# A change to a kernel

A Trainium2 kernel in Tile. Each change is traced through the code before it is run; then its result is given, and at the end why.

## The inputs

From the reference program:

~~~python
D_MODEL = 1024
BATCH = 1
SEQ = 512
DEPTH = 1
GRID_W = 64
CTX_LEN = 256
DN_HEADS = 4
DN_DK = 128
DN_DV = 128
DN_QK = DN_HEADS * DN_DK
DN_WIDTH = DN_HEADS * DN_DV
DN_CONV_DIM = 2 * DN_QK + DN_WIDTH
SHORT_CONV = 7
CHUNK = 64
CF_CH = 512
CF_K = 31
D_MIX = DN_WIDTH + CF_CH
OFF_Z = DN_CONV_DIM
OFF_BA = OFF_Z + DN_WIDTH
OFF_CF = OFF_BA + 4 * DN_HEADS
D_IN = OFF_CF + 2 * CF_CH
N_EXPERTS = 64
TOP_K = 6
N_GROUPS = 8
TOPK_GROUPS = 4
D_EXPERT = 256
D_SHARED = 256
ROUTED_SCALE = 2.5
MOE_BLOCK = 128
EPS = 1e-6
DEPTH_2 = 2
HEAD_DIM = 64
D_MIX_2 = D_MODEL
N_GH = 4
GROUP_W = N_GH * HEAD_DIM
IDX_HEADS = 8
IDX_DIM = 64
TOPK_MAX = 256
RET_THETA = 10000.0
GLA_DK = HEAD_DIM // 2
GLA_RANK = 16
GLA_TAU = 16.0
DIFF_DK = HEAD_DIM // 2
ROPE_THETA = 500000.0
ROPE_FRAC = 4
D_FF = 4 * D_MODEL
Q_BLOCK = 128
NEG_INF = -1e30
IN_COLS = sum(IN_SPLITS)
_drawn_inputs = setup_inputs
def setup_inputs(seed=0):
    out = dict(first_inputs(seed))
    for name, value in second_inputs(seed + 1).items():
        if name != "x":
            out[name + "_2"] = value
    return out
def setup_inputs(seed=0):
    import zlib
    import numpy as np
    out = dict(_drawn_inputs(seed))
    spreads = {}
    factors = {'c_ctx': 3.892,
     'dn_norm_g': 2.672,
     'cf_ln_g': 2.974,
     'cf_ln_b': 3.465,
     'attn_pre_g_2': 2.794,
     'attn_post_g_2': 5.723,
     'mlp_pre_g_2': 5.631,
     'mlp_post_g_2': 5.83,
     'gla_ba_2': 5.307,
     'lam_q1_2': 5.341,
     'lam_k1_2': 4.022,
     'lam_q2_2': 8.0,
     'lam_k2_2': 6.051,
     'head_norm_g_2': 5.362}
    for name, (base, spread) in spreads.items():
        noise = np.random.default_rng([zlib.crc32(name.encode()), seed]).standard_normal(out[name].shape)
        drawn = base * np.exp(spread * noise) if base else spread * noise
        out[name] = jnp.asarray(drawn.astype(out[name].dtype))
    for name, factor in factors.items():
        out[name] = (out[name] * factor).astype(out[name].dtype)
    return out
~~~

## The kernel

This version passes the check below. Parts that the changes do not touch are left out, as marked.

~~~python
import math
from contextlib import ExitStack
import numpy as np
import concourse.bass as bass
import concourse.tile as tile
from concourse import mybir
F32 = mybir.dt.float32
F32R = mybir.dt.float32r
BF = mybir.dt.bfloat16
I32 = mybir.dt.int32
U32 = mybir.dt.uint32
AF = mybir.ActivationFunctionType
OP = mybir.AluOpType
# ... lines 14 to 16 left out
P = 128
T = 512
NT = 4
D = 1024
# ... lines 21 to 23 left out
NE = 64
CAP = 128
BIG = 1.0e6
# ... lines 27 to 32 left out
FIRST = 2
TWICE = (2, 3)
# ... lines 35 to 37 left out
RINGB = 1
# ... lines 39 to 41 left out
CAPS = (128, 128, 96, 80, 72, 64, 56, 48, 48, 40, 40, 32, 32, 24, 24, 16)
# ... lines 43 to 45 left out
def _consts():
    c = {}
    r = np.arange(P)
    ch, pos = r // 64, r % 64
    same = ch[:, None] == ch[None, :]
# ... lines 51 to 129 left out
    at = np.cumsum((0,) + cuts)
# ... lines 131 to 171 left out
class Kern:
    def __init__(self, tc, ins, outs):
        self.tc, self.nc, self.I, self.O = tc, tc.nc, ins, outs
# ... lines 175 to 179 left out
        self.behind, self.held = [], []
    def pool(self, name, bufs=1, space=None, es=None, side=None):
# ... lines 182 to 195 left out
        return self.psum.tile(list(shape), dt, tag=tag, name="ps_" + tag, bufs=self.banks[tag])
# ... lines 197 to 202 left out
        self.psum = self.pool("psum", space=PSUM, es=self.pses)
# ... lines 204 to 217 left out
        self.at = {}
# ... lines 219 to 232 left out
    def C(self, name):
        return self.at[name]
# ... lines 235 to 250 left out
    def split(self, hi, lo, src, eng=None):
# ... lines 252 to 254 left out
        raw = (pool or self.ring).tile([P, KD * RING_W], F32, tag="raw", name="raw")
# ... lines 256 to 273 left out
    def mm3(self, out, wh, wl, xh, xl, first, last):
        mm = self.nc.tensor.matmul
        i = mm(out, wh, xh, start=first, stop=False)
        if self.behind:
            self.tc.add_manual_dep(self.behind.pop().ins, i.ins.name, mybir.DependencyInfo(mybir.DependencyClass.NoSync, mybir.DependencyReason.DATA), reason="order")
# ... lines 279 to 300 left out
        nc.vector.tensor_scalar(b, v.bitcast(I32), 1, None, op0=OP.logical_shift_right)
# ... lines 302 to 321 left out
    def on_rows(self, pool, col):
        dst = pool.tile([P, D], F32, name="cb")
# ... lines 324 to 329 left out
    def first_mods(self, es, a1, a2, ct):
# ... lines 331 to 333 left out
        scr = [self.hl.tile([P, D], F32, tag="wl", name="mdt") for _ in range(2)]
# ... lines 335 to 340 left out
        for j, raw in zip(range(8), raws):
# ... lines 342 to 366 left out
    def stats(self, x, n, pool, tag):
# ... lines 368 to 382 left out
        nc.vector.tensor_scalar(v, p, 1.0 / D, EPS, op0=OP.mult, op1=OP.add)
# ... lines 384 to 387 left out
    def mod_tile(self, k, x, A, B, rb, dst, n, pool, tp=None):
# ... lines 389 to 412 left out
    def block1_mix(self):
        nc, I = self.nc, self.I
# ... lines 415 to 426 left out
        self.ring = self.pool("ring", bufs=2, es=esr, side="right")
# ... lines 428 to 455 left out
        def chunk(c0, n, cuts=(P, P)):
            v = self.load_w(w_in, c0, n)
            o, parts = 0, []
            for m in cuts:
                wh, wl = (self.hl.tile([P, KD * P], F32R, tag=x, name=x)[:, :KD * m].rearrange("p (k n) -> p k n", k=KD) for x in ("wh", "wl"))
                self.split(wh, wl, v[:, :, o:o + m], nc.gpsimd)
                parts.append((wh, wl))
# ... lines 463 to 465 left out
        def mods(pool, n=2):
            i = done[0]
            done[0] += n
            raw = pool.tile([P, n * D], F32, tag="raw" if n == 2 else "rawm", name="rawm", bufs=1 if n == 1 else None)
            nc.sync.dma_start(raw, I["w_mod"][:, D * (16 + i):D * (16 + i + n)])
# ... lines 471 to 479 left out
        for act, nt, dst in ((hc, 2, self.bac), (hx, 4, self.bax)):
# ... lines 481 to 497 left out
        for p in range(2):
            R = self.preps([(Sc, t, d, self.kcc, self.vcc, None, (work[0][d], pair[0][d]), "c0%d" % d) for d, t in ((0, p), (1, 1 - p))])
# ... lines 500 to 513 left out
        for j in range(2):
            for mm, w in enumerate(chunk(2064 + j * 256, 256)):
                nc.scalar.copy(self.cfy[:, 2 * j + mm], tile_p(w, 0))
            mods(self.ring)
            for _ in range(3):
                mods(rm, 1)
        for j in range(2):
# ... lines 521 to 524 left out
            mods(self.ring)
            for _ in range(3):
                mods(rm, 1)
        for j in range(2):
            for mm, w in enumerate(chunk(1536 + j * 256, 256)):
                nc.scalar.activation(self.zs[:, 2 * j + mm], tile_p(w, 0), AF.Silu)
            mods(self.ring)
            for _ in range(3):
# ... lines 533 to 535 left out
        work.append(self.delta_work(1, esr, "right"))
# ... lines 537 to 542 left out
        R = {}
        hd = [[[], []] for _ in range(2)]
        for zs in ((0, 1), (2, 3)):
            got = self.preps([(Sx, t, d, self.kc, self.vcm, self.qc, (work[z % 2][d], pair[z if z < 2 else 2 * (z - 2)][d]), "c%d%d" % (z % 2, d))
                              for z in zs for d, t in ((0, z), (1, 3 - z))])
            R.update({z: got[2 * j:2 * j + 2] for j, z in enumerate(zs)})
# ... lines 549 to 575 left out
            ps = [self.ps(tag=n) for n in ("c00", "c01", "c10", "c11")]
# ... lines 577 to 591 left out
    def delta_scalars(self, pool, nt, ba, kc, qc, tag, work):
        nc = self.nc
        t_ = lambda n, *shp, dt=F32: pool.tile([P] + list(shp), dt, name=tag + n)
        bav = ba.rearrange("p t (d x h) -> p t d x h", d=2, x=2)
        zz = t_("zz", nt, 2, 2, 4)
# ... lines 597 to 601 left out
        e, u, l, w = (t_(k, n) for k in ("e", "u", "l", "w"))
# ... lines 603 to 614 left out
        sp = l.rearrange("p (t d x h) -> p t d x h", t=nt, d=2, x=2)
        lnb, g = t_("lnb", nt, 8), t_("g", nt, 8)
        for d in range(2):
            c = slice(d * 4, d * 4 + 4)
            nc.vector.tensor_scalar(lnb[:, :, c], sp[:, :, d, 0], -1.0, None, op0=OP.mult)
            nc.vector.tensor_mul(g[:, :, c], sp[:, :, d, 1], bcm(self.nega[:, c], nt))
        def lnr(src, m):
            p = self.ps((P, nt, 4))
            for h in range(4):
                sq = work.tile([P, 4, P], F32, tag="vb" if h % 2 else "kb", name="sq").rearrange("p b c -> p (b c)")[:, :nt * P]
                nc.scalar.activation(sq, src[:, h], AF.Square)
                for t in range(nt):
                    nc.tensor.matmul(p[:, t, h:h + 1], sq[:, t * P:(t + 1) * P], self.ones1, start=True, stop=True)
            o = t_(m, nt, 4)
# ... lines 629 to 635 left out
        for t in range(nt):
            for d in range(2):
                c = slice(d * 4, d * 4 + 4)
                nc.tensor.matmul(gp[:, 0, t, c], self.C("tri%d" % d), g[:, t, c], start=True, stop=True)
            nc.tensor.matmul(gp[:, 1, t, :], self.C("same"), g[:, t, :], start=True, stop=True)
            for i in range(2):
                nc.tensor.matmul(gl[:, i, t, :], self.C("half%d" % i), g[:, t, :], start=True, stop=True)
        gc, gt = t_("gc", nt, 8), t_("gt", nt, 8)
        nc.vector.tensor_copy(gc, gp[:, 0])
        nc.vector.tensor_sub(gt, gp[:, 1], gc)
        r["gle"] = t_("gle", 2, nt, 8)
        nc.scalar.activation(r["gle"], gl, AF.Exp)
        lk8, nb, rb, sw, sk = (t_(k, nt, 8) for k in ("lk8", "nb", "rb", "sw", "sk"))
# ... lines 649 to 655 left out
        sb = t_("sb", nt, 8)
# ... lines 657 to 660 left out
        if qc is not None:
            lq = lnr(qc, "lq")
            rq = t_("rq", nt, 8)
# ... lines 664 to 669 left out
    def prep(self, S, t, d, kc, vc, qc, pools, stream):
# ... lines 671 to 678 left out
        e4 = bcm(self.C("estack"), 4)
        mm = nc.tensor.matmul
        def decays(key, mask, tag=None):
# ... lines 682 to 684 left out
            mm(p, self.C("same"), f(e), start=True, stop=False)
# ... lines 686 to 712 left out
        R = {}
# ... lines 714 to 736 left out
        off = lambda dst, name: diag(dst, lambda o, hs: nc.gpsimd.tensor_mul(o, n[hs], bcm(self.C(name)[hs], 4)))
        n4 = w_("n4", "erow")
        nc.gpsimd.tensor_mul(n4, n, bcm(self.C("b4"), 4))
# ... lines 740 to 743 left out
        for _ in range(2):
# ... lines 745 to 764 left out
        R["w"] = dp.tile([P, 4, P], F32, tag="wt", name="wt")
# ... lines 766 to 769 left out
    def preps(self, args):
        gens = [self.prep(*a) for a in args]
        out = [next(g) for g in gens]
        for g in gens:
            for _ in g:
                pass
        return out
    def step(self, S, R, st, d, t, i, first, last, o=None, o_first=False):
# ... lines 778 to 811 left out
    def delta_work(self, i, es, side=None):
        out = []
        for d in range(2):
# ... lines 815 to 818 left out
            out.append((dw, L))
# ... lines 820 to 822 left out
    def delta_consts(self, db):
# ... lines 824 to 831 left out
        for m, n in ((self.mstrict, "mstrict"), (self.mincl, "mincl")):
            for d in range(2):
                nc.gpsimd.tensor_copy(m[:, d], bcm(self.C(n)[:, d * 64:d * 64 + 64], 4))
        f = lambda a: a.rearrange("p d h i -> p d (h i)")
        self.mstrict, self.mincl = f(self.mstrict), f(self.mincl)
    def conformer(self, pool):
        nc = self.nc
        ys = []
        for t in range(4):
            src = self.cfy[:, t]
            y = pool.tile([P, T], F32, tag="cfc%d" % t, name="cfc")
            w = lambda j: self.V("cf_dw_w", (15 + j) * 4 + t)
            nc.vector.tensor_scalar(y, src, w(0), self.V("cf_dw_b", t), op0=OP.mult, op1=OP.add)
            for j in range(1, 8):
                m = T - 64 * j
                nc.vector.scalar_tensor_tensor(y[:, :m], src[:, 64 * j:], w(j), y[:, :m], op0=OP.mult, op1=OP.add)
                nc.vector.scalar_tensor_tensor(y[:, 64 * j:], src[:, :m], w(-j), y[:, 64 * j:], op0=OP.mult, op1=OP.add)
            ys.append(y)
# ... lines 850 to 904 left out
    def rms(self, xk, pool, n=KD, d=D, tag="rm", w=T):
# ... lines 906 to 909 left out
    def route(self, logits, R):
        nc, I = self.nc, self.I
# ... lines 912 to 922 left out
        nc.vector.tensor_reduce(m1, g(sel), axis=AX.X, op=OP.max)
        nc.vector.tensor_tensor(g(a), g(sel), bcl(m1, E8), op=OP.is_equal)
        nc.vector.tensor_reduce(c, g(a), axis=AX.X, op=OP.add)
        nc.vector.scalar_tensor_tensor(f(b), f(a), NEG, f(sel), op0=OP.mult, op1=OP.add)
        nc.vector.tensor_reduce(m2, g(b), axis=AX.X, op=OP.max)
# ... lines 928 to 939 left out
        nc.vector.tensor_mul(fx(y), fx(y), bcm(self.C("lower8"), NT))
        nc.vector.tensor_add(x, x, y)
        k = t3("rk", NT, G)
        nc.vector.tensor_reduce(k, x, axis=AX.X, op=OP.add)
# ... lines 944 to 954 left out
        W = sc
        nc.vector.tensor_mul(W, sc, S)
        ws = t3("rws", NT)
        nc.vector.tensor_reduce(ws, W, axis=AX.X, op=OP.add)
        nc.vector.reciprocal(ws, ws)
        nc.vector.tensor_scalar(ws, ws, 2.5, None, op0=OP.mult)
        nc.vector.tensor_mul(W, W, bcl(ws, NE))
# ... lines 962 to 967 left out
        pos, x4, y4 = b, fx(x), fx(y)
        nc.vector.scalar_tensor_tensor(pos, pp, 1.0, S, op0=OP.add, op1=OP.mult)
        nc.vector.tensor_scalar(pos, pos, -1.0, None, op0=OP.add)
        cp = self.ps((P, NE), tag="y")
        for t in range(NT):
            nc.tensor.matmul(cp, self.onesb, Sb[:, t], start=t == 0, stop=t == NT - 1)
# ... lines 974 to 976 left out
        c64 = lambda n: self.C(n)[:NE, :NE]
        cnt, keyc = t3("rcnt", 1)[:NE], t3("rkeyc", 1)[:NE]
        key, more, same, perm = (x4[:NE, q] for q in range(4))
        nc.vector.tensor_copy(cnt, cc[:NE, 0:1])
        nc.vector.tensor_add(key, cp[:NE], self.C("bias")[:NE])
        nc.vector.tensor_add(keyc, cnt, self.C("biasc")[:NE])
        nc.vector.tensor_scalar(same, key, keyc, None, op0=OP.is_equal)
        nc.vector.tensor_scalar(more, key, keyc, None, op0=OP.is_lt)
        nc.vector.tensor_mul(same, same, c64("before"))
# ... lines 986 to 989 left out
        cp = self.ps((P, 3, NE), tag="y")
        nc.tensor.matmul(cp[:, 0], self.C("pidx")[:NE].to_broadcast([NE, P]), perm, start=True, stop=True)
        nc.tensor.matmul(cp[:, 1], cnt.to_broadcast([NE, P]), perm, start=True, stop=True)
        nc.vector.tensor_copy(R["eid"], cp[:, 0])
        nc.vector.tensor_copy(R["eidi"], cp[0:1, 0])
        cc = self.ps((P, 8), tag="y")
        nc.tensor.matmul(cc[:NE, 0:1], perm, cnt, start=True, stop=True)
        for src, dst in ((pos, R["pos"]), (W, R["W"])):
            p = self.ps((P, NT, P), tag="tp")
            for t in range(NT):
                nc.tensor.transpose(p[:NE, t], src[:, t], self.ident)
# ... lines 1001 to 1006 left out
        def blocks(dst, cnt, cap, tmp):
            nc.vector.tensor_tensor(dst, cnt, cap, op=OP.is_gt)
            for q in range(1, -(-(T - CAPS[-1]) // CAP)):
                nc.vector.scalar_tensor_tensor(tmp, cap, float(CAP * q), cnt, op0=OP.add, op1=OP.is_lt)
                nc.vector.tensor_add(dst, dst, tmp)
        nb, tmp, nbc, cr = y4[:, 0], y4[:, 1], t3("rnbc", 1), t3("rcx", 1)
        blocks(nb, cp[:, 1], self.C("caps"), tmp)
        nc.vector.tensor_copy(cr[:NE], cc[:NE, 0:1])
        blocks(nbc[:NE], cr[:NE], self.C("capc")[:NE], tmp[:NE, 0:1])
        nc.tensor.matmul(cp[:, 2], nbc[:NE].to_broadcast([NE, P]), c64("before"), start=True, stop=True)
        nc.vector.tensor_copy(R["start"], cp[:, 2])
        nc.vector.tensor_add(R["end"], R["start"], nb)
        nc.vector.tensor_reduce(R["nov"], nb, axis=AX.X, op=OP.add)
        aux = R["aux"]
        nc.gpsimd.tensor_copy(aux[:, :, :, 0], self.C("pidx").unsqueeze(2).to_broadcast([P, NT, NE]))
        for t in range(NT):
            nc.gpsimd.memset(aux[:, t, :, 1], float(t))
        nc.gpsimd.memset(aux[:, :, :, 2], 1.0)
        self.parts(aux[:, :, :, 3:6], R["W"], a)
        es.close()
    def parts(self, dst, W, tmp):
        nc = self.nc
        d = lambda q: dst[:, :, :, q] if len(dst.shape) == 4 else dst[:, :, q]
        nc.vector.tensor_copy(d(0), W)
        nc.vector.tensor_sub(tmp, W, d(0))
        nc.vector.tensor_copy(d(1), tmp)
        nc.vector.tensor_sub(tmp, tmp, d(1))
        nc.vector.tensor_copy(d(2), tmp)
    def slots(self, pos, aux, n, cap, pool, tag, bufs):
        nc = self.nc
        p = self.ps((P, n, 6), tag="sl")
        for j in range(n):
            oh = pool.tile([P, NT, CAP], BF, tag="oneh", name="oneh", bufs=3)[:, :, :cap]
            nc.vector.tensor_tensor(oh, bcm(self.C("iota128")[:, :cap], NT), bcl(pos(j), cap), op=OP.is_equal)
# ... lines 1041 to 1058 stand in the diff
            if isinstance(ring, list):
                ring.append(ring.pop(0))
            raw = (ring[-1] if isinstance(ring, list) else ring).tile([P, KD * RING_W], F32, tag="raw", name="raw")
            self.loaded = (eng or self.nc.sync).dma_start(raw[:, :2048], w[:, 2048 * i:2048 * i + 2048])
            out.append(raw[:, :2048].rearrange("p (k n) -> p k n", k=k))
        return out[1:] + out[:1]
    def gather(self, src):
        xg = self.xgs[self.nxg % len(self.xgs)][:src.shape[0]]
        self.nxg += 1
# ... lines 1068 to 1074 stand in the diff
        wg, wu, wd = W
        lo, hi = slice(0, cap), slice(64, 64 + cap)
        xT = pool.tile([P, KD, CAP], F32, tag="xT", name="xT", bufs=2)[:, :, :cap]
        for j in range(2):
            p = self.ps((P, 4, cap), tag="tp")
            for k in range(4):
                nc.tensor.transpose(p[:, k], xg[:, (4 * j + k) * P:(4 * j + k + 1) * P], self.ident[:cap, :cap])
            nc.scalar.copy(xT[:, 4 * j:4 * j + 4], p)
        yield
        pair = cap <= 64
# ... lines 1085 to 1095 left out
        h = pool.tile([CAP, 256], F32, tag="eh", name="eh", bufs=2)[:cap]
        nc.scalar.activation(h, gate, AF.Silu)
        nc.vector.scalar_tensor_tensor(h, h, wt, up, op0=OP.mult, op1=OP.mult)
        yield
        hT = pool.tile([P, 2, CAP], F32, tag="ehT", name="ehT", bufs=2)[:, :, :cap]
        p = self.ps((P, 2, cap), tag="tp")
        for k in range(2):
            nc.tensor.transpose(p[:, k], h[:, k * P:(k + 1) * P], self.ident[:cap, :cap])
        nc.vector.tensor_copy(hT, p)
        yield
        y = pool.tile([CAP, D], F32, tag="ey", name="ey", bufs=2)[:cap]
        ps = [self.ps(tag="y")] * 2 if pair else [self.ps(tag="y") for _ in range(2)]
        os_ = [ps[0][lo], ps[1][hi if pair else lo]]
        for k in range(2) if pair else ():
            for n, o in enumerate(os_):
                mm(o, hT[:, k], wd[:, k, n * T:(n + 1) * T], start=k == 0, stop=k == 1)
        for n, o in enumerate(os_):
# ... lines 1113 to 1120 stand in the diff
        cp = self.pool("moec", es=es)
        self.consts("moe", cp, nc.gpsimd)
        self.trib = cp.tile([P, P], BF, name="trib")
# ... lines 1124 to 1131 stand in the diff
        self.alias = {"tp": ["c00", "c01"], "gu": ["c10", "c11"], "y": ["ax", "st0", "st1"], "sl": ["dn"]}
        ahead = self.pool("ringA", bufs=6, es=es)
        sp = self.sp = self.pool("slots", es=es)
        es1 = self.es1
        self.subs = (nc.gpsimd,)
        self.esh.close()
        h = self.h2
        b = self.pool("moe1", es=es1, side="right")
        self.hlM = self.pool("hlM", bufs=1, es=es1, side="right")
        R["aux"] = cp.tile([P, NT, NE, 6], BF, name="Raux")
        self.xgs = [cp.tile([CAP, D], F32, name="xg%d" % i) for i in range(4)]
# ... lines 1143 to 1151 stand in the diff
        nc.scalar.copy(lt, self.mtile(self.rw, 0, h, m=NE))
        lg = self.ps((P, NT, NE))
        for t in range(NT):
            nc.tensor.transpose(lg[:, t], lt[:, t * P:(t + 1) * P], self.ident[:NE, :NE])
# ... lines 1156 to 1168 stand in the diff
            due.setdefault(max(0, at - 6), []).append(g)
        def sl(e, n, b=0):
            pos = R["pos"][:, :, e:e + n]
            if b:
                q = sp.tile([P, NT, n], F32, name="pos2")
# ... lines 1174 to 1182 stand in the diff
        for g in due.pop(0, ()):
            sl(*g)
        for i in range(3):
            start(i)
        esb = ExitStack()
        ring = [self.pool("ringB", bufs=RINGB, es=esb)] * RINGB + [ahead] * 6
        self.hl, self.nhl = [self.hlM, self.hlS, self.hlS, self.hlM], 0
        for j in range(2):
            self.wgu[j, 1] = self.split_w(self.raws[j][:, :, P:])[0]
        wd = self.split_w(self.load_w(I["shared"], 512, 256).rearrange("p a b -> p (a b)").rearrange("p (k n) -> p k n", k=2))
        Ws = dict(enumerate(Ws))
        Ws[FIRST] = self.expert_any(R["eidi"][:, FIRST:FIRST + 1], ring, self.loaded)
        s_h = [b.tile([P, 2, T], F32R, name=n) for n in ("s_hh", "s_hl")]
        self.stream = "gu"
        for m in range(2):
            g = b.tile([P, T], F32, tag="sg_", name="sg_", bufs=2)
            nc.scalar.activation(g, self.mtile(self.wgu[0, m], 0, h), AF.Silu)
            nc.vector.tensor_mul(g, g, self.mtile(self.wgu[1, m], 0, h))
            self.split(s_h[0][:, m], s_h[1][:, m], g)
        for m in range(KD):
            p = self.ps(tag="gu" if m % 2 else "y")
            for k in range(2):
                c = slice(m % 4 * P, m % 4 * P + P)
                self.mm3(p, wd[m // 4][0][:, k, c], wd[m // 4][1][:, k, c], s_h[0][:, k], s_h[1][:, k], k == 0, k == 1)
            nc.vector.scalar_tensor_tensor(self.x[:, m], p, self.gt2[:, m:m + 1], self.x[:, m], op0=OP.mult, op1=OP.add)
        es1.close()
        b2 = self.pool("moe2", es=esb)
        ring += [self.pool("ringD", bufs=RINGD, es=esb)] * RINGD
        ov = cp.tile([P, 1], F32, name="ov")
        left = cp.tile([P, 1], I32, name="left")
        def begin(i):
# ... lines 1214 to 1220 stand in the diff
        self.sc_2 = self.cst.tile([P, KD], F32, name="sc_2")
        nc.scalar.activation(self.sc_2, self.V("c_2", 0, KD), AF.Silu)
        self.pend = self.mods(0, range(0, MODS_B * 256, 256), [ring] * MODS_B)
        begin(0)
        for i in range(n + 1):
            for g in due.pop(i, ()):
                sl(*g)
            if i + 3 < n:
                start(i + 3)
            if i == 48:
                self.cb = self.on_rows(b2, lambda k: self.sc_2[:, k:k + 1])
            if i >= 50 and i % 4 == 0:
                self.pend.pop(0)()
            if i + 1 < n:
                begin(i + 1)
            if i:
                next(runs[i - 1])
            if i < n:
                next(runs[i])
            if i:
                for _ in runs[i - 1]:
                    pass
        for f in self.pend:
            f()
        nc.vector.tensor_copy(left, R["nov"])
# ... lines 1246 to 1253 stand in the diff
        esb.close()
        es.close()
    def moe_ahead(self):
        es = self.es1 = ExitStack()
        self.ring = self.pool("ringW", bufs=2, es=es, side="right")
        self.hlS = self.pool("hlS", bufs=2, es=es, side="right")
        self.mr = self.pool("moer", es=es, side="right")
        self.sqa = self.mr.tile([P, T], F32, name="sqa")
# ... lines 1262 to 1268 stand in the diff
        self.esh = ExitStack()
        self.mhw = self.pool("mhw", es=self.esh, side="right")
    def norm_half(self, i):
        nc, h, bh = self.nc, self.h2, self.mhw
        if not i:
            nc.vector.scalar_tensor_tensor(self.A2, self.ss2[:, 8:16], 1.0, self.V("g_ffn", 0, 8), op0=OP.add, op1=OP.mult)
        self.alias["tp"] = ["c00", "c01"] if i else ["ax", "dn"]
        for k in range(KD):
# ... lines 1277 to 1286 left out
    def shared_ahead(self):
        I = self.I
        raw = self.ring.tile([P, KD * RING_W], F32, tag="raw", name="rw")[:, :KD * NE]
# ... lines 1290 to 1296 left out
        raw = self.load_w(I["shared"], 0, 256)
# ... lines 1298 to 1301 left out
    def square(self, k, i):
# ... lines 1303 to 1311 left out
        else:
            self.nsq.append(sq)
    def second_norm(self, i):
# ... lines 1315 to 1322 left out
        nc.vector.tensor_scalar(v, p, 1.0 / D, EPS, op0=OP.mult, op1=OP.add)
        self.rb = self.spread(self.rsqrt(v, self.mr, "nr%d" % i), 2, "st%d" % i)[:, :HT].rearrange("p (t i) -> p t i", i=P)
    def load_rows(self, pool):
        self.ys = [pool.tile([P, D], F32, name="ys%d" % t) for t in range(NT)]
        for t in range(NT):
            self.nc.sync.dma_start(self.ys[t], self.yrows[t * P:(t + 1) * P])
# ... lines 1329 to 1335 left out
    def expert_any(self, eid, ring, after=None):
        with self.tc.issue_after(after.ins) if after else ExitStack():
            ev = self.nc.sync.value_load(eid[0:1, 0:1], min_val=0, max_val=NE - 1)
        return self.expert_load(self.I["experts"][bass.ds(ev, 1)].rearrange("o p n -> (o p) n"), ring)
    def overflow(self, R, ov, pool, bufs=1):
        nc = self.nc
        t_ = lambda n, *s, dt=F32, k=1: pool.tile([P] + list(s), dt, tag="o" + n, name="o" + n, bufs=k)
        oh, a, b3 = t_("oh", NE), t_("a", NE), t_("b3", NT, NE)
        val, eid, blk, s1 = (t_(n, 1) for n in ("val", "eid", "blk", "s1"))
        nc.vector.tensor_scalar(oh, R["start"], ov, None, op0=OP.is_le)
        nc.vector.scalar_tensor_tensor(oh, R["end"], ov, oh, op0=OP.is_gt, op1=OP.mult)
        nc.vector.tensor_reduce(val, oh, axis=AX.X, op=OP.add)
        nc.vector.tensor_mul(a, oh, R["eid"])
        nc.vector.tensor_reduce(eid, a, axis=AX.X, op=OP.add)
        nc.vector.tensor_mul(a, oh, R["start"])
        nc.vector.tensor_reduce(s1, a, axis=AX.X, op=OP.add)
        nc.vector.tensor_sub(blk, ov, s1)
        nc.vector.tensor_mul(a, oh, self.C("caps"))
        nc.vector.tensor_reduce(s1, a, axis=AX.X, op=OP.add)
        nc.vector.scalar_tensor_tensor(blk, blk, float(CAP), s1, op0=OP.mult, op1=OP.add)
        nc.vector.tensor_scalar(s1, val, -BIG, BIG, op0=OP.mult, op1=OP.add)
        nc.vector.tensor_add(blk, blk, s1)
        eidi = t_("eidi", 1, dt=I32, k=bufs)
        nc.vector.tensor_copy(eidi, eid)
        def pick(src, n):
            o = t_(n, NT)
            nc.vector.tensor_mul(b3, src, bcm(oh, NT))
            nc.vector.tensor_reduce(o, b3, axis=AX.X, op=OP.add)
            return o
        pos, W = pick(R["pos"], "pos"), pick(R["W"], "W")
        nc.vector.tensor_scalar(pos, pos, blk, None, op0=OP.subtract)
        aux = t_("aux", NT, 6, dt=BF)
        nc.vector.tensor_copy(aux, R["aux"][:, :, 0])
        tmp = t_("tmp", NT)
        self.parts(aux[:, :, 3:6], W, tmp)
        return self.slots(lambda j: pos, lambda j, t: aux[:, t], 1, CAP, self.sp, "os", bufs) + (eidi,)
    def positions(self, w):
        nc, I = self.nc, self.I
        pi = w.tile([P, T], I32, name="posi")
        nc.gpsimd.dma_start(pi, bass.AP(tensor=I["positions_2"].tensor, offset=I["positions_2"].offset, ap=[[0, P], [1, T]]))
# ... lines 1376 to 1378 left out
    def rope_tables(self, w, pf, q):
        nc = self.nc
        c1 = 6.28125
        c2 = float(np.float32(2 * math.pi - c1))
        c2 = float(np.float32(round(c2 * 2 ** 20) / 2 ** 20))
        c3 = float(2 * math.pi - c1 - c2)
        magic = 1.5 * 2 ** 23
        an, n, r, m = (w.tile([P, T], F32, tag="rw" + k, name="rw" + k) for k in "anrm")
        nc.vector.tensor_scalar(an, pf, self.C("inv")[:, q:q + 1], None, op0=OP.mult)
# ... lines 1388 to 1395 left out
        for src, name, dst in ((r, "sin", self.sin), (m, "cos", self.cos)):
            nc.vector.tensor_scalar(src, src, lim, -lim, op0=OP.min, op1=OP.max)
            o = self.tab.tile([P, T], F32, name="%s%d" % (name, q))
            nc.scalar.activation(o, src, AF.Sin)
            dst.append(o)
    def rope(self, p, q, o, scale=None, lo=0):
# ... lines 1402 to 1409 left out
        nc.tensor.matmul(r, self.C("rot%d" % q), x, start=True, stop=True)
# ... lines 1411 to 1439 left out
    def softmax_rows(self, s, W, pool, tag):
        nc = self.nc
        m = pool.tile([P, 1], F32, tag=tag + "m", name="smm", bufs=2)
        nc.vector.tensor_reduce(m, s, axis=AX.X, op=OP.max, negate=True)
        e = pool.tile([P, T], F32, tag=tag + "e", name="sme", bufs=2)
        z = pool.tile([P, 1], F32, tag=tag + "z", name="smz", bufs=2)
        nc.scalar.activation(e[:, :W], s, AF.Exp, bias=m, accum_out=z)
        nc.vector.reciprocal(z, z)
        return e[:, :W], z
# ... lines 1449 to 1462 left out
    def head_out(self, i, centre, pool, gate=None):
        nc = self.nc
        y = self.yf[:, i]
        if centre:
            c = self.ps(tag="a")
            nc.tensor.matmul(c, self.C("centre"), y, start=True, stop=True)
# ... lines 1469 to 1472 left out
        for t in range(NT):
            nc.tensor.matmul(p[:, t], sq[:, t * P:(t + 1) * P], self.C("head2"), start=True, stop=True)
# ... lines 1475 to 1486 left out
    def dsa(self, l, w_in, y, b, out):
# ... lines 1488 to 1490 left out
        def dup(p, rest, dst, scale=None):
# ... lines 1492 to 1495 left out
            mm(c, self.C("dup")[:64], x[:64], start=True, stop=True)
            mm(r, self.C("rotd")[:64], x[:64], start=True, stop=True)
# ... lines 1498 to 1511 left out
        def pairs(p, q, k, t, last=True):
            x, hs = q
            W, c = (t + 1) * P, slice((t - 1) * P, t * P)
            mm(p[:, :W], x[:, c], k[0][:, :W], start=True, stop=False)
            mm(p[:, :W], x[hs, c], k[1][hs, :W], start=False, stop=last)
# ... lines 1517 to 1524 left out
        ps = [self.ps(tag=tag) for _, _, _, tag in specs]
# ... lines 1526 to 1532 left out
        qi.append(index(self.mtiles([(w3[0], 0, P, "pj")], self.h, lo=(P,))[0], 3))
# ... lines 1534 to 1538 left out
        def scores(t):
            W = (t + 1) * P
            acc[t] = b.tile([P, W], F32, name="a_acc%d" % t)
            for h in range(8):
                p = self.ps()
                pairs(p, qi[h // 2][h % 2], ki, t)
                if h == 0:
                    nc.vector.tensor_scalar(acc[t], p[:, :W], 0.0, wi[:, t, 0:1], op0=OP.max, op1=OP.mult)
                else:
                    r = rr[h % 2]
                    nc.scalar.activation(r[:, :W], p[:, :W], AF.Relu)
                    nc.vector.scalar_tensor_tensor(acc[t], r[:, :W], wi[:, t, h:h + 1], acc[t], op0=OP.mult, op1=OP.add)
            nc.gpsimd.memset(acc[t][0:64, W - 64:], NEG)
# ... lines 1552 to 1560 left out
        def attend(t):
            W = (t + 1) * P
            for m in range(2):
                pts = []
                for i in range(2):
                    p = self.ps()
                    mm(p[:, :W], q[m][half[i], t * P:(t + 1) * P], kk[half[i], :W], start=True, stop=False)
                    mm(p[:, :W], self.identb, drop[t], start=False, stop=True)
                    e, z = self.softmax_rows(p[:, :W], W, b, "a")
                    nc.vector.tensor_scalar(e, e, z, None, op0=OP.mult)
                    pts.append(self.transposed_weights(e, t, b))
# ... lines 1572 to 1576 left out
        for t in range(1, NT):
            mine, other = largest(t), attend(t - 1)
            for _ in mine:
                next(other)
            for _ in other:
# ... lines 1582 to 1584 left out
        for _ in attend(3):
# ... lines 1586 to 1588 left out
    def retention(self, w_in, y, b, out):
# ... lines 1590 to 1606 left out
        dec = self.C("decay").rearrange("p (h n) -> p h n", h=4)
        for m in range(2):
            for t in range(NT):
                W = (t + 1) * P
                ss = []
                for i, hs in enumerate(half):
# ... lines 1613 to 1616 left out
                    nc.vector.tensor_mul(s[:, :t + 1].rearrange("p d i -> p (d i)"), p[:, :W], dec[:, 2 * m + i, :W])
                    ss.append([s[:, t - j] for j in range(t + 1)])
# ... lines 1619 to 1628 left out
        nc.vector.scalar_tensor_tensor(dst, t, 1.0, p, op0=OP.add, op1=OP.mult)
    def gla(self, l, w_in, y, b, out):
        nc, I = self.nc, self.I
# ... lines 1632 to 1637 left out
        at = b.tile([16, T], F32, tag="c_d", name="c_at", bufs=2)
        nc.scalar.copy(at, self.mtile(self.chunk(w_in, 2504, 16)[0], 0, self.h, m=16, tag="pj"))
# ... lines 1640 to 1660 left out
        for t in range(NT):
            mm(bp[:, t * P:(t + 1) * P], ln[:, t], self.C("tri0"), start=True, stop=True)
# ... lines 1663 to 1709 left out
        for n in range(7):
# ... lines 1711 to 1714 left out
            nc.vector.tensor_mul(sn, p, self.C("hmask"))
            if n:
                nc.vector.scalar_tensor_tensor(sn, S[n], el[:, n:n + 1], sn, op0=OP.mult, op1=OP.add)
            S.append(sn)
# ... lines 1719 to 1738 left out
    def diff(self, l, w_in, y, b, out):
        nc, I = self.nc, self.I
# ... lines 1741 to 1748 left out
        nc.vector.tensor_reduce(ls, lp, axis=AX.X, op=OP.add)
# ... lines 1750 to 1760 left out
        for m in range(2):
            for t in range(NT):
                W = (t + 1) * P
                pts = []
                for i in range(2):
                    es_ = []
                    for c in range(2):
                        o = 64 * i + 32 * c
                        p = self.ps()
                        mm(p[:, :W], q[m][o:o + 32, t * P:(t + 1) * P], kk[m][o:o + 32, :W], start=True, stop=False, tile_position=(o, 0))
                        mm(p[:, W - P:W], self.rowb[o:o + 1, 0], self.rowb[o:o + 1, 1], start=False, stop=True, tile_position=(o, 0))
                        es_.append(self.softmax_rows(p[:, :W], W, b, "d%d" % c))
# ... lines 1773 to 1776 left out
                    pts.append(self.transposed_weights(e0, t, b))
                self.weigh(pts, v, [slice((2 * m + i) * 64, (2 * m + i + 1) * 64) for i in range(2)], t, y[:, m])
            out(m)
    def mods(self, l, cols, rings=None, n=2):
        def piece(c0, ring):
            if isinstance(ring, list):
                ring.append(ring.pop(0))
            raw = (ring[-1] if isinstance(ring, list) else ring or self.ring).tile([P, n * D], F32, tag="raw", name="rawm")
            self.nc.sync.dma_start(raw, self.I["mod_w_2"][l][:, KD * c0:KD * c0 + n * D])
# ... lines 1786 to 1798 left out
    def layer(self, l):
        nc, I = self.nc, self.I
# ... lines 1801 to 1816 left out
        for tag, side, name, gi, run in (
# ... lines 1818 to 1822 left out
            if name == "dif":
                self.step_ = 4
                self.stream = "a"
                ring = self.pool("mraw", bufs=1, es=esm, side=here)
                self.cb = self.on_rows(ring, lambda k: self.sc_2[:, k:k + 1])
                self.stream = tag
                self.pend = self.mods(l, range(MODS_1 * 256, 6 * D, 256) if l else range(MODS_B * 256, 5 * D, 256), [ring] * 24)
# ... lines 1830 to 1847 left out
        b2 = self.pool("lay4", es=es2, side=here)
# ... lines 1849 to 1858 left out
        if l == 0:
            ring = self.pool("mraw", bufs=1, es=es2, side=here)
            self.cb = self.on_rows(ring, lambda k: self.sc_2[:, k:k + 1])
        for g in range(4):
# ... lines 1863 to 1865 left out
            f = [[b2.tile([P, T], F32R, tag=n, name=n, bufs=8) for _ in range(KD)] for n in ("ffh", "ffl")]
            for js in ((0,), (1,), (2,), (3,)) if g else ((0, 1), (2,), (3,)):
                j = js[0]
                ws = [self.chunk(I["mlp_w1_2"][l], g * D + q * 256, 256) for q in js]
# ... lines 1870 to 1874 left out
                else:
                    ps = [self.ps() for _ in specs]
# ... lines 1877 to 1883 left out
            if l == 0 and g == 0:
                self.step_ = 2
                self.pend = self.mods(0, range(5 * D, 6 * D, P), [ring] * 8, 1) + self.mods(1, range(0, MODS_1 * 256, P), [ring] * 48, 1)
            for j in range(4 if g < 3 else 2):
                w = self.chunk(I["mlp_w2_2"][l], g * D + j * 256, 256)
# ... lines 1889 to 1894 left out
        ws = [self.chunk(I["mlp_w2_2"][l], g * D + j * 256, 256) for j in range(2, 4)]
# ... lines 1896 to 1902 left out
        def tile(i, s):
            p = self.ps()[:, :HT]
            for k in ks:
                x = [h[k] if isinstance(h, list) else h[:, k] for h in act]
                self.mm3(p, ws[i][0][:, k], ws[i][1][:, k], x[0][:, s], x[1][:, s], k == ks[0], k == ks[-1])
            put(o[:, 4 + i, s], p)
            bt.add(4 + i, s)
# ... lines 1910 to 1925 left out
    def own_squares(self, pool, tags):
# ... lines 1927 to 1936 left out
        nc.vector.tensor_scalar(self.sx, p, 1.0 / D, EPS, op0=OP.mult, op1=OP.add)
    def arrive(self):
# ... lines 1939 to 1953 left out
        for a in (0, HT):
            s = slice(a, a + HT)
            self.stream = "pj"
            p = [self.ps((P, 2), tag="a") for _ in range(n)]
# ... lines 1958 to 1964 left out
            for t in range(n):
                nc.vector.tensor_scalar(v[:, t:t + 1], p[t][:, 0:1], 1.0 / D, EPS, op0=OP.mult, op1=OP.add)
            r = self.rsqrt(v, pool, "vr%d" % a)
            nc.vector.tensor_mul(u, r, r)
            for t in range(n):
                nc.vector.scalar_tensor_tensor(u[:, t:t + 1], p[t][:, 1:2], 1.0 / D, u[:, t:t + 1], op0=OP.mult, op1=OP.mult)
# ... lines 1971 to 1979 left out
            rbs.append(rb)
            last.append(i)
# ... lines 1982 to 1989 left out
    def tables(self):
        nc = self.nc
        self.consts("two", self.tab, nc.sync)
        self.lev = self.tab.tile([P, len(GLA_LEVELS) + 1, 64], I32, name="lev")
        self.rowb = self.tab.tile([P, 2, P], BF, name="rowb")
        self.mask0b = self.tab.tile([P, P], BF, name="mask0b")
        with ExitStack() as e1:
            self.consts("pre", self.pool("pre", es=e1), nc.sync)
            nc.vector.tensor_copy(self.lev.rearrange("p l i -> p (l i)"), self.C("levels"))
            nc.vector.tensor_copy(self.rowb[:, 0], self.C("row0"))
            nc.vector.tensor_copy(self.rowb[:, 1], self.C("row1"))
            nc.vector.tensor_copy(self.mask0b, self.C("mask0"))
    def block2(self):
        nc, I = self.nc, self.I
        es = ExitStack()
        self.ring = self.pool("ringC", bufs=2, es=es)
# ... lines 2006 to 2030 left out
        dst = [self.acc[:, i, s] for i in range(self.n)]
# ... lines 2032 to 2097 left out
~~~

## The check

Each version is built for the chip and then run in the instruction-level simulator with its race detector on. The run must end, and the outputs must be finite and agree with the reference within bounds. A version can fail by a data race, a semaphore race, a deadlock, NaN or inf, wrong values, a read of memory that it has not written, or a refusal by the build. The simulator fills memory that was never written with NaN and refuses most reads of bytes that still belong to an earlier tile. Tile gives a tile its slot at its first write; tiles of one tag take their slots in the order in which the code first writes them, while other ready work may be reordered; a deadlock over slots is found when the kernel is built.

## Change 1, to the kernel above

~~~diff
--- before.py
+++ after.py
@@ -1041,18 +1041,16 @@
             for t in range(NT):
                 nc.tensor.matmul(p[:cap, j], oh[:, t], aux(j, t), start=t == 0, stop=t == NT - 1)
         t_ = lambda m, *s, dt=F32, k=bufs: pool.tile([P] + list(s), dt, tag=tag + m, name=tag + m, bufs=k)[:cap]
-        v, a, iv, u = t_("v", n, 6, k=2), t_("a", n, k=2), t_("iv", n, k=2), t_("u", n, k=2)
-        src, dst, wt = t_("src", n, dt=I32), t_("dst", n, dt=I32), t_("wt", n)
+        v, a, iv = t_("v", n, 6, k=2), t_("a", n, k=2), t_("iv", n, k=2)
+        src, wt = t_("src", n, dt=I32), t_("wt", n)
         nc.vector.tensor_copy(v, p[:cap])
         nc.vector.scalar_tensor_tensor(a, v[:, :, 1], 128.0, v[:, :, 0], op0=OP.mult, op1=OP.add)
         nc.vector.tensor_scalar(iv, v[:, :, 2], -1.0, 1.0, op0=OP.mult, op1=OP.add)
-        nc.vector.scalar_tensor_tensor(u, iv, BIG, a, op0=OP.mult, op1=OP.add)
-        nc.vector.tensor_copy(src, u)
-        nc.vector.scalar_tensor_tensor(u, iv, self.spare[:cap], a, op0=OP.mult, op1=OP.add)
-        nc.vector.tensor_copy(dst, u)
+        nc.vector.scalar_tensor_tensor(a, iv, BIG, a, op0=OP.mult, op1=OP.add)
+        nc.vector.tensor_copy(src, a)
         nc.vector.tensor_add(wt, v[:, :, 3], v[:, :, 4])
         nc.vector.tensor_add(wt, wt, v[:, :, 5])
-        return src, dst, wt
+        return src, wt
     def expert_load(self, w, ring=None, eng=None):
         out = []
         for i, k in ((2, 2), (0, KD), (1, KD)):
@@ -1068,7 +1066,7 @@
         self.nc.gpsimd.indirect_dma_start(out=xg, out_offset=None, in_=self.hrows,
                                           in_offset=bass.IndirectOffsetOnAxis(ap=src, axis=0), bounds_check=T - 1, oob_is_err=False)
         return xg
-    def expert(self, W, dst, wt, xg, pool):
+    def expert(self, W, src, wt, xg, pool):
         nc = self.nc
         mm = nc.tensor.matmul
         cap = xg.shape[0]
@@ -1113,8 +1111,8 @@
             for k in () if pair else range(2):
                 mm(o, hT[:, k], wd[:, k, n * T:(n + 1) * T], start=k == 0, stop=k == 1)
             (nc.vector.tensor_copy if n else nc.scalar.copy)(y[:, n * T:(n + 1) * T], o)
-        nc.gpsimd.indirect_dma_start(out=self.yrows, out_offset=bass.IndirectOffsetOnAxis(ap=dst, axis=0), in_=y,
-                                     in_offset=None, bounds_check=T + P - 1, oob_is_err=True, compute_op=OP.add)
+        nc.gpsimd.indirect_dma_start(out=self.yrows, out_offset=bass.IndirectOffsetOnAxis(ap=src, axis=0), in_=y,
+                                     in_offset=None, bounds_check=T - 1, oob_is_err=False, compute_op=OP.add)
     def moe(self):
         nc, I = self.nc, self.I
         es = ExitStack()
@@ -1124,8 +1122,6 @@
         self.onesb = cp.tile([P, P], BF, name="onesb")
         nc.gpsimd.tensor_copy(self.trib, self.C("before"))
         nc.gpsimd.tensor_copy(self.onesb, self.C("ones"))
-        self.spare = cp.tile([P, 1], F32, name="spare")
-        nc.gpsimd.tensor_scalar(self.spare, self.C("pidx"), float(T), None, op0=OP.add)
         R = {n: cp.tile([P] + s, F32, name="R" + n) for n, s in
              (("pos", [NT, NE]), ("start", [NE]), ("end", [NE]), ("nov", [1]), ("W", [NT, NE]), ("eid", [NE]))}
         R["eidi"] = cp.tile([1, NE], I32, name="Reidi")
@@ -1143,9 +1139,8 @@
         self.nxg = 0
         for x in self.xgs:
             nc.gpsimd.memset(x, 0.0)
-        for i in range(0, T + P, CAP):
-            n = min(CAP, T + P - i)
-            nc.scalar.dma_start(self.yrows[i:i + n], self.xgs[0][:n])
+        for i in range(0, T, CAP):
+            nc.scalar.dma_start(self.yrows[i:i + CAP], self.xgs[0])
         Ws = [self.expert_load(I["experts"][e], ahead, nc.scalar) for e in range(FIRST)]
         self.stream = "y"
         lt = b.tile([NE, T], F32, tag="sg_", name="lt", bufs=2)
@@ -1156,13 +1151,15 @@
         self.stream = "sl"
         self.route(lg, R)
         got = {}
-        long, short = [e for e in range(FIRST, NE) if CAPS[e // 4] > 64], [e for e in range(NE) if CAPS[e // 4] <= 64]
+        long = [e for e in range(FIRST, NE) if CAPS[e // 4] > 64 and e not in TWICE]
+        long[8:8] = TWICE
+        short = [e for e in range(NE) if CAPS[e // 4] <= 64]
         seq = list(range(FIRST))
         while long or short:
-            seq += long[:1] + short[:2]
+            seq += short[:2] + long[:1]
             del long[:1], short[:2]
         lists = [(e, b) for e in seq for b in range(2 if e in TWICE else 1)]
-        groups = [(e, 4 if e in (0, 60) else 8, 0) for e in (0,) + tuple(range(4, NE, 8))] + [(TWICE[0], len(TWICE), 1)]
+        groups = [(0, FIRST, 0), (TWICE[0], len(TWICE), 0), (TWICE[0], len(TWICE), 1)] + [(e, min(8, NE - e), 0) for e in range(4, NE, 8)]
         due = {}
         for g in groups[1:]:
             at = min(i for i, (e, q) in enumerate(lists) if g[0] <= e < g[0] + g[1] and q == g[2])
@@ -1174,9 +1171,9 @@
                 nc.vector.tensor_scalar(q, pos, -float(CAP), None, op0=OP.add)
                 pos = q
             for j, x in enumerate(zip(*[[a[:, j:j + 1] for j in range(n)] for a in self.slots(
-                    lambda j: pos[:, :, j], lambda j, t: R["aux"][:, t, e + j], n, CAPS[e // 4], sp, "s2" if b else "s", 1 if b else 5)])):
+                    lambda j: pos[:, :, j], lambda j, t: R["aux"][:, t, e + j], n, CAPS[e // 4], sp, "s2" if b else "s3" if e < 4 else "s", 1 if e < 4 else 5)])):
                 got[e + j, b] = [q[:CAPS[(e + j) // 4]] for q in x]
-        sl(0, 4)
+        sl(*groups[0])
         xg = {}
         def start(i):
             xg[i] = self.gather(got[lists[i]][0])
@@ -1214,7 +1211,7 @@
             e, b = lists[i]
             if e not in Ws:
                 Ws[e] = self.expert_any(R["eidi"][:, e:e + 1], ring, self.loaded)
-            runs.append(self.expert(Ws[e], *got[e, b][1:], xg.pop(i), b2))
+            runs.append(self.expert(Ws[e], *got[e, b], xg.pop(i), b2))
             next(runs[i])
         runs = []
         n = len(lists)
@@ -1246,8 +1243,8 @@
         nc.vector.memset(ov, 0.0)
         n = nc.values_load(left[0:1, 0:1], min_val=0, max_val=NE)
         with self.tc.For_i(0, n, 1):
-            src, dst, wt, eid = self.overflow(R, ov, b2)
-            for _ in self.expert(self.expert_any(eid, ahead), dst, wt, self.gather(src), b2):
+            src, wt, eid = self.overflow(R, ov, b2)
+            for _ in self.expert(self.expert_any(eid, ahead), src, wt, self.gather(src), b2):
                 pass
             nc.vector.tensor_scalar(ov, ov, 1.0, None, op0=OP.add)
         self.subs = (nc.gpsimd, nc.vector, nc.vector)
@@ -1262,7 +1259,7 @@
         self.nsq = []
         dr = self.pool("moed", space=DRAM)
         self.hrows = dr.tile([T, D], F32, name="hrows")
-        self.yrows = dr.tile([T + P, D], F32, name="yrows")
+        self.yrows = dr.tile([T, D], F32, name="yrows")
         b = self.pool("moeh", es=es, side="right")
         self.h2 = [b.tile([P, KD, T], F32R, name=n) for n in ("mhh", "mhl")]
         self.A2 = b.tile([P, KD], F32, name="A2")
~~~

### Trace

1. The diff, hunk by hunk.
   - `slots`: tiles `u` and `dst` go. `a` is updated in place, `src` is copied from `a`, and two values are returned.
   - `gather` is unchanged. `expert` takes `src` in place of `dst`.
   - Scatter: the offset is `src`, with `bounds_check=T - 1` and `oob_is_err=False`.
   - `moe`: `self.spare` goes. The zero fill of `yrows` covers only T rows.
   - List order: `TWICE` moves into the middle of `long`, shorts come before longs, and the groups are redrawn.
   - `sl`: new tag prefix "s3" for e < 4 with one buffer. The first call is `sl(*groups[0])`.
   - `begin`, the overflow loop and the `yrows` shape follow from these.

2. Slot arithmetic. `scalar_tensor_tensor(a, iv, BIG, a, ...)` is an elementwise update at identical addresses. With a filled slot iv=0 and a is the token number. With an empty slot iv=1, a=0 and the result is 1.0e6, exact in fp32 and far above T-1. `src` is I32 by `tensor_copy`, as before. The operands are SBUF F32 on VectorE. Nothing wrong here.

3. Scatter. Do empty slots harm a row? Index 1000000 exceeds 511 and `oob_is_err=False` drops it, as the gather already does. The Trainium skill says a destination index repeated in one accumulating DMA loses additions. Filled slots of one expert name distinct tokens and the empty ones are dropped, so the valid indices are unique.

4. `yrows` shape. The fill loop gives i=0,128,256,384, each with 128 rows from `self.xgs[0]`, which is [128, D] and memset to zero. `load_rows` reads rows t*P to (t+1)*P for t=0..3, at most 511. Rows 512 and up have no printed reader. Closed by `self.yrows[t * P:(t + 1) * P]`.

5. Arity. `slots` returns (src, wt), and the zip in `sl` stores two-element lists. `got[lists[i]][0]` is src, and `expert(Ws[e], *got[e, b], xg.pop(i), b2)` passes W, src, wt, xg, pool. `overflow` returns `slots(...) + (eidi,)`, three values, unpacked as three. Consistent.

6. The order by hand. `CAPS[e // 4] > 64` holds for e up to 19. `long` without `TWICE` is 4..19, and inserting at 8 gives 4..11, 2, 3, 12..19. `short` is 20..63. `seq` is then 0, 1, 20, 21, 4, 22, 23, 5, 24, 25, 6, ..., 34, 35, 11, 36, 37, 2, 38, 39, 3, 40, 41, 12, and so on. In `lists`, (0,0) is 0, (1,0) is 1, (20,0) is 2, (21,0) is 3, (4,0) is 4, (11,0) is 25, (36,0) is 26, (37,0) is 27, (2,0) is 28, (2,1) is 29, (3,0) is 32, (3,1) is 33 and (12,0) is 36. The total is 66 entries. Previously (2,0) stood at index 2.

7. Are the slot tables ready in time? Due times are: group 4 at 0, group 20 at 0, group 28 at 14-6=8, group 36 at 20, (2,2,0) at 22, (2,2,1) at 23, group 12 at 30, 44 at 34, 52 at 46, 60 at 56. `start(i + 3)` for (2,0) is called at i=25, after 22. `start(2)` needs expert 20, and group 20 is popped by `due.pop(0, ())` before it. All are ready.

8. Are the slot tiles overwritten too soon? Tag "s" has 5 buffers: groups 4, 20, 28, 36, 12 fill them. Group 44 needs one of these slots at i=34, after group 4's last use at index 25. Groups 52 at 46 and 60 at 56 need two more, and groups 20 (last use 12) and 28 (last use 24) are done by then. Tag "s3" with one buffer holds experts 0 and 1, finished by i=2, then (2,2,0) at 22. "s2" is written once. No premature reuse, even with the scatter now reading src late.

9. Weights. Which experts are loaded before the loop? `Ws = [self.expert_load(...) for e in range(FIRST)]` loads 0 and 1, six raws in `ahead` with bufs=6. Then `Ws[FIRST] = self.expert_any(R["eidi"][:, FIRST:FIRST + 1], ring, self.loaded)` loads expert 2 through `ring`, which is `[ringB]*RINGB + [ahead]*6` with RINGB=1. That line is untouched, and its result now has its first reader at index 28, not 2. What else wants those slots in between?

10. Ring by hand. `ring.append(ring.pop(0))` and `ring[-1]` give expert 2's first raw (wd) the single ringB slot. Its next two take `ahead` slots, the first two that expert 0 gives up. Then `ring += [ringD]*RINGD`. `begin(0)` and `begin(1)` load nothing. `begin(2)` sees e=20, not in `Ws`, and loads three raws; `begin(3)` e=21 three, `begin(4)` e=4 three, and so on. Entries 2 to 27 are 26 experts, none preloaded, so 78 raws are requested before expert 2 is read. RINGD's value is left out, but each raw tile holds at least 2048 F32, 8 KiB per partition; 78 of them would need 624 KiB against the roughly 208 KiB usable in SBUF. The ring therefore comes round to ringB well before entry 28.

11. At that request the one ringB slot still belongs to expert 2's wd. It is released only once all its accessors are done, and these are the matmuls `mm(o, hT[:, k], wd[:, k, ...])` of `runs[28]` and `runs[29]`, both on `Ws[2]`. The same applies to the two `ahead` slots: after four more `ahead` writes the pool wants one of them.

12. Could expert 2's computation be moved ahead to free the slot? `runs[28]` takes `xg.pop(28)`, written by `gather` into `self.xgs[28 % 4]`, which is `xgs[0]`. That is one of four fixed tiles, also written and read by entries 0, 4, ..., 24. The gather for 28 must follow entry 24's transposes of `xgs[0]`, and entry 24's y tile and scatter follow its weights. Entry 24 is expert 35, whose raws come after the blocked request in the same first-write order. Entries 4, 8, 12 and so on form the same chain. So the blocked load waits for expert 2's matmuls, these wait for the gather into `xgs[0]`, this waits for earlier experts, and they wait for weights behind the blocked load. The cycle does not depend on the schedule.

13. Remaining places. PSUM tags and stream names do not change. `self.spare` has no remaining printed use. In the overflow loop, `self.expert_any(eid, ahead)` uses a plain pool after the list is done and adds no hold. SBUF use falls except for the small "s3" tiles.

14. Weighing. The scatter, the smaller `yrows` and the table timing all hold. The early load of expert 2 does not: it keeps the only ringB slot and two `ahead` slots until entry 28, while about 78 loads must pass through the rotation first. Slot allocation should find this cycle at build, before any value can be compared. The forecast is a deadlock.

Verdict before the run: it deadlocks (chance of passing: 4 in 100).

### Result

The version deadlocked.

~~~text
DeadlockException: Deadlock detected!
Tile raw_6300 (needed by I-6301, InstDMACopy from kernel.py::1060) is waiting for a slot of tag 'raw' (without tag= or offset=, a tile's tag is its name) of pool 'ringB' (bufs=1); all of that tag's slots are held by raw_5971.
Tile xT_6439 (needed by I-6445, InstTensorCopy from kernel.py::1080) is waiting for a slot of tag 'xT' (without tag= or offset=, a tile's tag is its name) of pool 'moe2' (bufs=2); all of that tag's slots are held by xT_6304, xT_6372.
Tile ps_c00_6507 (needed by I-6508, InstMatmult from kernel.py::1079) is waiting for a slot of tag 'c00' of pool 'psum' (bufs=1); all of that tag's slots are held by ps_c00_6446.
Tile swt_8685 (needed by I-8691, InstTensorTensor from kernel.py::1051) is waiting for a slot of tag 'swt' (without tag= or offset=, a tile's tag is its name) of pool 'slots' (bufs=5); all of that tag's slots are held by swt_5863, swt_5924, swt_6743, swt_7612, swt_8369.
Tile ssrc_8684 (needed by I-8690, InstTensorCopy from kernel.py::1050) is waiting for a slot of tag 'ssrc' (without tag= or offset=, a tile's tag is its name) of pool 'slots' (bufs=5); all of that tag's slots are held by ssrc_5862, ssrc_5923, ssrc_6742, ssrc_7611, ssrc_8368.
Tile sv_10279 (needed by I-10284, InstTensorCopy from kernel.py::1046) is waiting for a slot of tag 'sv' (without tag= or offset=, a tile's tag is its name) of pool 'slots' (bufs=2); all of that tag's slots are held by sv_8681, sv_9550.
If the tiles on a line above must be live at the same time, raise bufs= for their tag or give some of them another tag.
  line 2091, in kernel: with tile.TileContext(nc) as tc:
~~~

## Trying a fix

Steps 9 to 12 found this fault. `raw_5971` is likely expert 2's `wd` in `ringB` (bufs=1), unread until entry 28; `raw_6300` waits for that slot, and the xT and PSUM lines follow. The preload must fetch the expert at `seq[FIRST]`, now 20.

~~~diff
--- before.py
+++ after.py
@@ -1189,5 +1189,5 @@
         wd = self.split_w(self.load_w(I["shared"], 512, 256).rearrange("p a b -> p (a b)").rearrange("p (k n) -> p k n", k=2))
         Ws = dict(enumerate(Ws))
-        Ws[FIRST] = self.expert_any(R["eidi"][:, FIRST:FIRST + 1], ring, self.loaded)
+        Ws[seq[FIRST]] = self.expert_any(R["eidi"][:, seq[FIRST]:seq[FIRST] + 1], ring, self.loaded)
         s_h = [b.tile([P, 2, T], F32R, name=n) for n in ("s_hh", "s_hl")]
         self.stream = "gu"
~~~

Expert 20 is used at entry 2, so its ringB and two `ahead` slots come free early. The next rotation asks for ringB in `begin(4)`, for expert 4's second load, and only entry 2 must finish first. Expert 2 is then loaded by `begin(28)` and serves entries 28 and 29. No tile is added. What remains is a hidden fault in the new scatter or slot tables, which the recount did not find. Chance of passing: 88 in 100.

The patched version passed the check.

The run confirms that preloading expert 20 removes the deadlock; the patched version was not run on a chip. The patch cures the fault for the check, adds no order, and keeps every part of the change. That ringB returns at "expert 4's second load" assumes that the left-out lines of `mods` take no ring entry before `begin(0)`. The pass does not confirm that count.

## Why change 1 failed

The rule is the check's, that tiles of one tag are first written in code order, together with step 11's, that a slot is free only once all its tile's accessors are done. The last reader of the ringB tile must therefore not depend on the load that waits for its slot, nor on work that is stuck behind that load. Before the change this held by list order: the long-first `seq` put expert 2 at entry 2, so neither of its entries depended on the next load into ringB, which by the rotation alone is in `begin(5)`.

On a chip. The build stops while the instructions are being ordered, so no program exists and nothing reaches a chip.

The trace in hindsight. Step 9 decided it, by asking who first reads the preloaded weights. Recounts agree: 66 entries, expert 2 at 28 and 29, 26 experts and 78 raws between.

Step 10 proves the return of ringB by a size bound because `RINGD` is left out. The rotation alone gives the fifth load after the preload, in entry 3, if the left-out lines of `mods` take no ring entry first. Step 11's "the pool wants one of them" is a guess, and the message names no `ahead` slot. Step 12's "same first-write order" goes further than the rule, which orders tiles of one tag; the message shows `xT` held instead. The patched version keeps the edits of steps 2 to 8 and passes, which supports them together and tests none of them alone.

To carry over. When a change reorders a work list, check each load issued before the loop against the new order: count the rotation to the next request for its slot, and see that its last reader can run without the load that makes that request. The reader may stand later in the code: by the rotation alone, the patched version asks for ringB in `begin(4)`, before the code writes entry 2's last matmuls, and these need nothing from that load.
